# GELU of the expert scores during the attention phase: tanh on ScalarE with the polynomial and gating products on VectorE

A Trainium2 kernel in raw Bass, reviewed for correctness before it was run.

## The reference

~~~python
import jax, jax.numpy as jnp
from jax import lax
import numpy as np
D_MODEL = 1024
BATCH = 1
SEQ = 128
DEPTH = 2
DEC_BATCH = 1
DEC_SEQ = 512
PAST_LEN = 128
GRID_W = 64
HEAD_DIM = 64
FNET_GROUPS = 8
FNET_GROUP_DIM = 64
FNET_WIDTH = FNET_GROUPS * FNET_GROUP_DIM
CONV_WIDTH = 512
CONV_K = 31
ATTN_HEADS = 8
ATTN_KV_HEADS = 2
ATTN_GROUP = ATTN_HEADS // ATTN_KV_HEADS
ATTN_Q = ATTN_HEADS * HEAD_DIM
ATTN_KV = ATTN_KV_HEADS * HEAD_DIM
WIN_HEADS = 8
WIN_KV_HEADS = 2
WIN_GROUP = WIN_HEADS // WIN_KV_HEADS
WIN_Q = WIN_HEADS * HEAD_DIM
WIN_KV = WIN_KV_HEADS * HEAD_DIM
WINDOW = 128
Q_BLOCK = 128
ROPE_THETA = 10000.0
N_BRANCH = 4
IN_SIZES = (FNET_WIDTH, 2 * CONV_WIDTH, ATTN_Q, ATTN_KV, ATTN_KV, WIN_Q, WIN_KV, WIN_KV, N_BRANCH * D_MODEL)
IN_COLS = sum(IN_SIZES)
N_KEYS = 128
N_EXPERTS = N_KEYS * N_KEYS
PEER_HEADS = 8
PEER_QDIM = 256
PEER_HALF = PEER_QDIM // 2
PEER_TOPK = 16
PEER_CHUNK = 128
EPS = 1e-6
NEG_INF = -1e30
kernel_name = "hybrid_diffusion_prefix_peer_step"
def rmsnorm(x, g):
    xf = x.astype(jnp.float32)
    y = xf * lax.rsqrt(jnp.mean(jnp.square(xf), -1, keepdims=True) + EPS)
    return (y * g.astype(jnp.float32)).astype(x.dtype)
def modulation(cond, w, b):
    ada = jax.nn.silu(cond) @ w + b
    ada = ada.reshape(cond.shape[0], 1, 6, D_MODEL)
    return tuple(ada[:, :, i] for i in range(6))
def axial_rope(s):
    n_rows = s // GRID_W
    row = jnp.repeat(jnp.arange(n_rows), GRID_W).astype(jnp.float32)
    col = jnp.tile(jnp.arange(GRID_W), n_rows).astype(jnp.float32)
    n_f = HEAD_DIM // 4
    inv = 1.0 / (ROPE_THETA ** (jnp.arange(n_f, dtype=jnp.float32) / n_f))
    ang = jnp.concatenate([row[:, None] * inv, col[:, None] * inv], axis=-1)
    return jnp.cos(ang), jnp.sin(ang)
def apply_rope(x, cos, sin):
    half = HEAD_DIM // 2
    shp = (1, x.shape[1]) + (1,) * (x.ndim - 3) + (half,)
    c = cos.reshape(shp).astype(x.dtype)
    s_ = sin.reshape(shp).astype(x.dtype)
    x1, x2 = x[..., :half], x[..., half:]
    return jnp.concatenate([x1 * c - x2 * s_, x1 * s_ + x2 * c], axis=-1)
def block_attention(q, k, v, sink):
    b, sq, kvh, g, hd = q.shape
    nb = sq // Q_BLOCK
    scale = hd ** -0.5
    qb = jnp.moveaxis(q.reshape(b, nb, Q_BLOCK, kvh, g, hd), 1, 0)
    def one(qi):
        s = jnp.einsum("bqhgd,bkhd->bhgqk", qi, k).astype(jnp.float32) * scale
        if sink is not None:
            sc = jnp.broadcast_to(sink.astype(jnp.float32)[None, :, :, None, None], (b, kvh, g, Q_BLOCK, 1))
            p = jax.nn.softmax(jnp.concatenate([s, sc], axis=-1), axis=-1)[..., :-1]
        else:
            p = jax.nn.softmax(s, axis=-1)
        return jnp.einsum("bhgqk,bkhd->bqhgd", p.astype(v.dtype), v)
    o = lax.map(one, qb)
    return jnp.moveaxis(o, 0, 1).reshape(b, sq, kvh, g, hd)
def window_attention(q, k, v, k_ctx, v_ctx, sink):
    b, s, kvh, g, hd = q.shape
    nb = s // Q_BLOCK
    span = 3 * Q_BLOCK
    scale = hd ** -0.5
    pad = ((0, 0), (Q_BLOCK, Q_BLOCK), (0, 0), (0, 0))
    kp = jnp.pad(k, pad)
    vp = jnp.pad(v, pad)
    qb = jnp.moveaxis(q.reshape(b, nb, Q_BLOCK, kvh, g, hd), 1, 0)
    rel = (jnp.arange(span)[None, :] - Q_BLOCK) - jnp.arange(Q_BLOCK)[:, None]
    near = jnp.abs(rel) <= WINDOW
    sink_col = jnp.broadcast_to(sink.astype(jnp.float32)[None, :, :, None, None], (b, kvh, g, Q_BLOCK, 1))
    def one(args):
        qi, blk = args
        start = blk * Q_BLOCK
        kw = lax.dynamic_slice_in_dim(kp, start, span, axis=1)
        vw = lax.dynamic_slice_in_dim(vp, start, span, axis=1)
        kpos = start - Q_BLOCK + jnp.arange(span)
        valid = near & ((kpos >= 0) & (kpos < s))[None, :]
        s_loc = jnp.einsum("bqhgd,bkhd->bhgqk", qi, kw).astype(jnp.float32) * scale
        s_loc = jnp.where(valid, s_loc, NEG_INF)
        s_ctx = jnp.einsum("bqhgd,bkhd->bhgqk", qi, k_ctx).astype(jnp.float32) * scale
        p = jax.nn.softmax(jnp.concatenate([s_loc, s_ctx, sink_col], axis=-1), axis=-1).astype(v.dtype)
        return (jnp.einsum("bhgqk,bkhd->bqhgd", p[..., :span], vw)
                + jnp.einsum("bhgqk,bkhd->bqhgd", p[..., span:-1], v_ctx))
    o = lax.map(one, (qb, jnp.arange(nb)))
    return jnp.moveaxis(o, 0, 1).reshape(b, s, kvh, g, hd)
def fourier_mix(u):
    b, s, _ = u.shape
    ug = u.reshape(b, s, FNET_GROUPS, FNET_GROUP_DIM).astype(jnp.float32)
    f = jnp.fft.fft2(ug, axes=(1, 3), norm="ortho").real
    return f.reshape(b, s, FNET_WIDTH).astype(u.dtype)
def conformer_conv(u, w_dw, b_dw, ln_g, ln_b):
    a, gte = jnp.split(u, 2, axis=-1)
    h = a * jax.nn.sigmoid(gte)
    h = lax.conv_general_dilated(h, w_dw[:, None, :].astype(h.dtype), (1,), [(CONV_K // 2, CONV_K // 2)],
                                 dimension_numbers=("NWC", "WIO", "NWC"),
                                 feature_group_count=CONV_WIDTH) + b_dw
    hf = h.astype(jnp.float32)
    mu = jnp.mean(hf, -1, keepdims=True)
    var = jnp.mean(jnp.square(hf - mu), -1, keepdims=True)
    hn = (hf - mu) * lax.rsqrt(var + EPS) * ln_g.astype(jnp.float32) + ln_b.astype(jnp.float32)
    return jax.nn.silu(hn).astype(u.dtype)
def mixer_block(h, lp, rope, ctx_kv):
    b, s, _ = h.shape
    offs = [int(o) for o in np.cumsum(IN_SIZES)[:-1]]
    f_in, c_in, aq, ak, av, wq, wk, wv, gl = jnp.split(h @ lp["w_in"], offs, axis=-1)
    aq = rmsnorm(aq.reshape(b, s, ATTN_KV_HEADS, ATTN_GROUP, HEAD_DIM), lp["q_norm_g"])
    ak = rmsnorm(ak.reshape(b, s, ATTN_KV_HEADS, HEAD_DIM), lp["k_norm_g"])
    av = av.reshape(b, s, ATTN_KV_HEADS, HEAD_DIM)
    wq = wq.reshape(b, s, WIN_KV_HEADS, WIN_GROUP, HEAD_DIM)
    wk = wk.reshape(b, s, WIN_KV_HEADS, HEAD_DIM)
    wv = wv.reshape(b, s, WIN_KV_HEADS, HEAD_DIM)
    sink = lp["win_sink"].reshape(WIN_KV_HEADS, WIN_GROUP)
    if ctx_kv is None:
        o_attn = block_attention(aq, ak, av, None)
        o_win = block_attention(wq, wk, wv, sink)
        ctx_tensors = (ak, av, wk, wv)
    else:
        cos, sin = rope
        ka_ctx, va_ctx, kw_ctx, vw_ctx = ctx_kv
        aq, ak = apply_rope(aq, cos, sin), apply_rope(ak, cos, sin)
        wq, wk = apply_rope(wq, cos, sin), apply_rope(wk, cos, sin)
        o_attn = block_attention(aq, jnp.concatenate([ak, ka_ctx], axis=1),
                                 jnp.concatenate([av, va_ctx], axis=1), None)
        o_win = window_attention(wq, wk, wv, kw_ctx, vw_ctx, sink)
        ctx_tensors = None
    y_f = fourier_mix(f_in) @ lp["w_fourier_out"]
    y_c = conformer_conv(c_in, lp["conv_dw"], lp["conv_b"], lp["conv_ln_g"], lp["conv_ln_b"]) @ lp["w_conv_out"]
    y_a = o_attn.reshape(b, s, ATTN_Q) @ lp["w_attn_out"]
    y_w = o_win.reshape(b, s, WIN_Q) @ lp["w_win_out"]
    gates = jax.nn.sigmoid(gl.reshape(b, s, N_BRANCH, D_MODEL) + lp["b_gate"])
    merged = gates[:, :, 0] * y_f + gates[:, :, 1] * y_c + gates[:, :, 2] * y_a + gates[:, :, 3] * y_w
    return merged @ lp["w_out"], ctx_tensors
def peer_ffn(h, w_q, subkeys, u_tab, v_tab):
    b, s, d = h.shape
    hc_all = h.reshape(-1, PEER_CHUNK, d)
    def one(hc):
        q = (hc @ w_q).reshape(PEER_CHUNK, PEER_HEADS, 2, PEER_HALF)
        sc = jnp.einsum("chpd,pkd->chpk", q, subkeys).astype(jnp.float32)
        s_half, i_half = lax.top_k(sc, PEER_TOPK)
        cand = s_half[:, :, 0, :, None] + s_half[:, :, 1, None, :]
        cand_idx = i_half[:, :, 0, :, None] * N_KEYS + i_half[:, :, 1, None, :]
        cand = cand.reshape(PEER_CHUNK, PEER_HEADS, PEER_TOPK * PEER_TOPK)
        cand_idx = cand_idx.reshape(PEER_CHUNK, PEER_HEADS, PEER_TOPK * PEER_TOPK)
        top_s, top_pos = lax.top_k(cand, PEER_TOPK)
        eidx = jnp.take_along_axis(cand_idx, top_pos, axis=-1)
        gate = jax.nn.softmax(top_s, axis=-1)
        u = u_tab[eidx]
        v = v_tab[eidx]
        act = jax.nn.gelu(jnp.einsum("chkd,cd->chk", u, hc).astype(jnp.float32))
        return jnp.einsum("chk,chkd->cd", (gate * act).astype(v.dtype), v)
    return lax.map(one, hc_all).reshape(b, s, d)
def trunk_layer(x, mod, lp, rope, ctx_kv):
    sh1, sc1, g1, sh2, sc2, g2 = mod
    h = rmsnorm(x, lp["norm1_g"]) * (1 + sc1) + sh1
    mix, ctx_tensors = mixer_block(h, lp, rope, ctx_kv)
    x = x + g1 * mix
    h = rmsnorm(x, lp["norm2_g"]) * (1 + sc2) + sh2
    x = x + g2 * peer_ffn(h, lp["w_peer_q"], lp["peer_subkeys"], lp["peer_u"], lp["peer_v"])
    return x, ctx_tensors
def setup_inputs(seed: int = 0) -> dict:
    key = jax.random.key(seed)
    ks = iter(jax.random.split(key, 40))
    f32 = jnp.float32
    def nrm(shape, scale):
        return jax.random.normal(next(ks), shape, f32) * scale
    def gain(shape):
        return 1.0 + nrm(shape, 0.02)
    kv_shape = (DEC_BATCH, DEPTH, PAST_LEN, ATTN_KV_HEADS, HEAD_DIM)
    wkv_shape = (DEC_BATCH, DEPTH, PAST_LEN, WIN_KV_HEADS, HEAD_DIM)
    return {
        "x_prompt": nrm((BATCH, SEQ, D_MODEL), 1.0),
        "x_sample": nrm((DEC_BATCH, DEC_SEQ, D_MODEL), 1.0),
        "cache_attn_k": nrm(kv_shape, 1.0),
        "cache_attn_v": nrm(kv_shape, 1.0),
        "cache_win_k": nrm(wkv_shape, 1.0),
        "cache_win_v": nrm(wkv_shape, 1.0),
        "c": nrm((DEC_BATCH, D_MODEL), 1.0),
        "c_ctx": nrm((D_MODEL,), 1.0),
        "norm1_g": gain((DEPTH, D_MODEL)),
        "norm2_g": gain((DEPTH, D_MODEL)),
        "w_ada": nrm((DEPTH, D_MODEL, 6 * D_MODEL), 0.5 * D_MODEL ** -0.5),
        "b_ada": nrm((DEPTH, 6 * D_MODEL), 0.02),
        "w_in": nrm((DEPTH, D_MODEL, IN_COLS), D_MODEL ** -0.5),
        "b_gate": nrm((DEPTH, N_BRANCH, D_MODEL), 0.02),
        "w_fourier_out": nrm((DEPTH, FNET_WIDTH, D_MODEL), FNET_WIDTH ** -0.5),
        "conv_dw": nrm((DEPTH, CONV_K, CONV_WIDTH), CONV_K ** -0.5),
        "conv_b": nrm((DEPTH, CONV_WIDTH), 0.02),
        "conv_ln_g": gain((DEPTH, CONV_WIDTH)),
        "conv_ln_b": nrm((DEPTH, CONV_WIDTH), 0.02),
        "w_conv_out": nrm((DEPTH, CONV_WIDTH, D_MODEL), CONV_WIDTH ** -0.5),
        "q_norm_g": gain((DEPTH, HEAD_DIM)),
        "k_norm_g": gain((DEPTH, HEAD_DIM)),
        "w_attn_out": nrm((DEPTH, ATTN_Q, D_MODEL), ATTN_Q ** -0.5),
        "win_sink": nrm((DEPTH, WIN_HEADS), 1.0),
        "w_win_out": nrm((DEPTH, WIN_Q, D_MODEL), WIN_Q ** -0.5),
        "w_out": nrm((DEPTH, D_MODEL, D_MODEL), D_MODEL ** -0.5),
        "w_peer_q": nrm((DEPTH, D_MODEL, PEER_HEADS * PEER_QDIM), D_MODEL ** -0.5),
        "peer_subkeys": nrm((DEPTH, 2, N_KEYS, PEER_HALF), PEER_HALF ** -0.5),
        "peer_u": nrm((DEPTH, N_EXPERTS, D_MODEL), D_MODEL ** -0.5),
        "peer_v": nrm((DEPTH, N_EXPERTS, D_MODEL), PEER_HEADS ** -0.5),
        "final_norm_g": gain((D_MODEL,)),
    }
def reference(x_prompt, x_sample, cache_attn_k, cache_attn_v, cache_win_k, cache_win_v, c, c_ctx,
              norm1_g, norm2_g, w_ada, b_ada, w_in, b_gate, w_fourier_out, conv_dw, conv_b,
              conv_ln_g, conv_ln_b, w_conv_out, q_norm_g, k_norm_g, w_attn_out, win_sink, w_win_out,
              w_out, w_peer_q, peer_subkeys, peer_u, peer_v, final_norm_g):
    rope = axial_rope(x_sample.shape[1])
    xp, xs = x_prompt, x_sample
    ctx_out = []
    for l in range(DEPTH):
        lp = {
            "norm1_g": norm1_g[l], "norm2_g": norm2_g[l], "w_in": w_in[l], "b_gate": b_gate[l],
            "w_fourier_out": w_fourier_out[l], "conv_dw": conv_dw[l], "conv_b": conv_b[l],
            "conv_ln_g": conv_ln_g[l], "conv_ln_b": conv_ln_b[l], "w_conv_out": w_conv_out[l],
            "q_norm_g": q_norm_g[l], "k_norm_g": k_norm_g[l], "w_attn_out": w_attn_out[l],
            "win_sink": win_sink[l], "w_win_out": w_win_out[l], "w_out": w_out[l],
            "w_peer_q": w_peer_q[l], "peer_subkeys": peer_subkeys[l], "peer_u": peer_u[l], "peer_v": peer_v[l],
        }
        mod_ctx = modulation(c_ctx[None, :], w_ada[l], b_ada[l])
        xp, ctx_t = trunk_layer(xp, mod_ctx, lp, None, None)
        ctx_out.append(ctx_t)
        mod_lat = modulation(c, w_ada[l], b_ada[l])
        cached = (cache_attn_k[:, l], cache_attn_v[:, l], cache_win_k[:, l], cache_win_v[:, l])
        xs, _ = trunk_layer(xs, mod_lat, lp, rope, cached)
    y_prompt = rmsnorm(xp, final_norm_g)
    y_sample = rmsnorm(xs, final_norm_g)
    new_attn_k = jnp.stack([t[0] for t in ctx_out], axis=1)
    new_attn_v = jnp.stack([t[1] for t in ctx_out], axis=1)
    new_win_k = jnp.stack([t[2] for t in ctx_out], axis=1)
    new_win_v = jnp.stack([t[3] for t in ctx_out], axis=1)
    return (y_prompt, y_sample, new_attn_k, new_attn_v, new_win_k, new_win_v)
_drawn_inputs = setup_inputs
def setup_inputs(seed=0):
    import zlib
    import numpy as np
    out = dict(_drawn_inputs(seed))
    spreads = {}
    factors = {'cache_attn_k': 7.254,
     'cache_attn_v': 6.323,
     'cache_win_k': 4.402,
     'cache_win_v': 3.799,
     'norm1_g': 2.869,
     'norm2_g': 4.846,
     'b_gate': 8.0,
     'conv_b': 7.992,
     'conv_ln_g': 8.0,
     'conv_ln_b': 8.0,
     'q_norm_g': 8.0,
     'k_norm_g': 2.809,
     'win_sink': 8.0,
     'final_norm_g': 2.767}
    for name, (base, spread) in spreads.items():
        noise = np.random.default_rng([zlib.crc32(name.encode()), seed]).standard_normal(out[name].shape)
        drawn = base * np.exp(spread * noise) if base else spread * noise
        out[name] = __import__('jax').numpy.asarray(drawn.astype(out[name].dtype))
    for name, factor in factors.items():
        out[name] = (out[name] * factor).astype(out[name].dtype)
    return out
~~~

## The kernel before

This version passed the check below.

Parts that the change does not touch are left out, as marked.

~~~python
from contextlib import ExitStack
import numpy as np
import concourse.bass as bass
from concourse import mybir
F32 = mybir.dt.float32
I32 = mybir.dt.int32
U32 = mybir.dt.uint32
ALU = mybir.AluOpType
ACT = mybir.ActivationFunctionType
AX = mybir.AxisListType
P = 128
D = 1024
DEPTH = 2
KD = D // P
TILES = 5
TOK = TILES * P
LAT = TOK - P
HALF = TOK // 2
HEADS, KVH, HD = 8, 2, 64
GROUP = HEADS // KVH
UNITS = 2 * HEADS
TAPS = 31
PAD = TAPS // 2
CONV = 512
CJ = CONV // P
SPAN = P + 2 * PAD + LAT
CPAD = SPAN + 2 * PAD
EXPERTS = 16384
PH = 8
TOPK = 16
SLOTS = PH * TOPK
EPS = 1e-6
SCALE = HD ** -0.5
NEG = -1e30 / SCALE
N_MOD, N_CP, N_QP, N_MG, N_OP, N_PQ = 24, 4, 8, 32, 4, 8
AHEAD = 8
AT_CP = 0
AT_QP = AT_CP + N_CP
AT_MD = AT_QP + N_QP
AT_MG = AT_MD + N_MOD
AT_OP = AT_MG + N_MG
AT_PQ = AT_OP + N_OP
BLOCKS = AT_PQ + N_PQ
AGAIN = BLOCKS - AT_MG
LOADS = BLOCKS + AGAIN
WS = 4
def nth(l, n):
    return AHEAD + l * LOADS + n - (AHEAD if l == DEPTH - 1 and n >= AT_MG else 0)
def used(l, n):
    return WS + nth(l, n)
def ws_block(l, n):
    if n < AT_MD:
        return l * BLOCKS + N_MOD + n
    if n < AT_MG:
        m = n - AT_MD
        return l * BLOCKS + AHEAD + m if m < N_MOD - AHEAD else (l + 1) * BLOCKS + m - (N_MOD - AHEAD)
    return l * BLOCKS + n - (AGAIN if n >= BLOCKS else 0)
MODS = [[(l, q) for q in range(2, 6)] + [(l + 1, q) for q in range(2) if l + 1 < DEPTH] for l in range(DEPTH)]
MOD_AT = [{(None, -1): 0, (0, 4): 1, (0, 10): 2, (1, -1): 3, (1, 4): 4, (1, 9): 5}, {(None, -1): 0, (0, 5): 1, (1, -1): 2, (1, 6): 3}]
MOD_OUT = [{(n or 0, p + 1): j for (n, p), j in at.items()} for at in MOD_AT]
MOD_TP = [{(n or 0, p + 2): j for (n, p), j in at.items()} for at in MOD_AT]
MOD_ADD = [{(n or 0, p + 3): j for (n, p), j in at.items()} for at in MOD_AT]
SLOT_W = 2048
MG_W = 12 * P
CHUNKS = ((0, 1), (2, 3, 4))
WIDTH = tuple(len(c) * P for c in CHUNKS)
CHUNK = [c for c, tiles in enumerate(CHUNKS) for t in tiles]
PLACE = [tiles.index(t) * P for tiles in CHUNKS for t in tiles]
SPLIT = WIDTH[0]
ROW = 2 * D
DIAGS = 6
ATT_STEP = UNITS + 1
AT_MERGE = len(CHUNKS[1]) * ATT_STEP
MG_STEP = 1
AT_OUT = AT_MERGE + N_MG * MG_STEP
OUT_STEP = 4
AT_NORM = AT_OUT + len(CHUNKS[1]) * OUT_STEP
AT_ROWS = AT_NORM + len(CHUNKS[1])
AT_KEYS = AT_ROWS + len(CHUNKS[1])
KEY_STEP = 1
AT_END = AT_KEYS + UNITS * KEY_STEP
class Group:
    def __init__(self, tile, first, size, pe):
        self.tile, self.slots = tile, range(first, first + size)
        self.pe, self.dve = self.slots[:pe], self.slots[pe:]
        self.place = first % SLOTS
def groups():
    out = []
    for t in range(TILES):
        size = (2, 4)[CHUNK[t]]
        for n in range(t * SLOTS, (t + 1) * SLOTS, size):
            whole = len(out) < AT_MERGE or AT_END <= len(out) < 2 * SLOTS // 2 - 1
            out.append(Group(t, n, size, size if whole else size - 1))
    return out
GROUPS = groups()
N_GROUPS = len(GROUPS)
PE_SLOTS = [n for g in GROUPS for n in g.pe]
DVE_SLOTS = [n for g in GROUPS for n in g.dve]
PE_AT = {n: i for i, n in enumerate(PE_SLOTS)}
DVE_AT = {n: i for i, n in enumerate(DVE_SLOTS)}
PE_BY = [sum(n < (t + 1) * SLOTS for n in PE_SLOTS) for t in range(TILES)]
DVE_FIRST = {min(n for n in DVE_SLOTS if n >= t * SLOTS) for t in range(TILES)}
OPENS = [tuple(range(0, SLOTS, TOPK))] + [(0,)] * (TILES - 1)
OPENED = {(t, p): sum(map(len, OPENS[:t])) + i + 1 for t in range(TILES) for i, p in enumerate(OPENS[t])}
EARLY = 5
SELECTS = [(0, i) for i in range(4 * EARLY, 4 * PH)] + [(1, i) for i in range(4 * PH)]
SELECT_AT = [q for q in range(AT_OUT) if q >= AT_MERGE or q % 3 != 2][:len(SELECTS)]
SELECT = dict(zip(SELECT_AT, SELECTS))
HOMES = 15
FIRST = {0: "begin", 1: "queries0", 2: "queries0", 3: "queries0", 4: "queries0", 5: "queries0"}
LATER = {44: {6: "keys0"}, 104: {7: "attention", 8: "attention"}, 200: {14: "norm1"},
         240: {3: "queries1", 4: "queries1", 5: "queries1", 9: "queries1", 10: "queries1"}, 352: {11: "keys2"}, 400: {12: "keys3"},
         528: {13: "keys4"}}
KEYS_OF = {"keys0": 0, "keys2": 2, "keys3": 3, "keys4": 4}
GIVEN, LENT = 92, (3, 4, 5)
def rows_in_ring():
    homes, before, opened, free, last, fresh = [], [], [], list(FIRST), {}, dict(FIRST)
    for n in range(TILES * SLOTS):
        if n == GIVEN:
            free = [s for s in free if s not in LENT]
# ... lines 121 to 130 left out
HOME, BEFORE, OPENED_BY = rows_in_ring()
LAST_LENT = max(n for n in range(GIVEN) if HOME[n] in LENT)
TURN = [HOME[:n].count(HOME[n]) for n in range(TILES * SLOTS)]
TURNS = [HOME.count(s) for s in range(HOMES)]
GATE_ROWS = [(0, 0, 0), (0, 0, 1), (0, 1, 0), (0, 1, 1), (1, 0, 0), (1, 0, 1), (0, 1, 0), (0, 1, 1), (1, 1, 0), (1, 1, 1)]
ROWS_0 = 4
PP = {}
# ... lines 138 to 141 left out
PPW = _o
# ... lines 143 to 161 left out
SMALL = 1264
def program(nc, ws, cst, tabs, masks, ppd, cvec, rowd, fing, skd, kcd, vcd, tables, xin,
            y_out, nk_out):
    with ExitStack() as ctx:
        def sb(name, shape, dt=F32):
            return ctx.enter_context(nc.sbuf_tensor(name, shape, dt))
        def sig(name, per=1, first=0):
            return Sig(ctx.enter_context(nc.semaphore(name)), per, first)
        x = sb("x", [P, TILES, D])
        H = sb("H", [P, KD * TOK])
        hTc = [H[:, 0:KD * SPLIT].rearrange("p (k n) -> p k n", k=KD), H[:, KD * SPLIT:].rearrange("p (k n) -> p k n", k=KD)]
        A = sb("A", [P, 2560 + 1792 + 6400])
        Fin = A[:, 0:2560].rearrange("p (t n) -> p t n", t=TILES)
        V = A[:, 2560:4352].rearrange("p (b n) -> p b n", b=7)
        TM = A[:, 4352:10752].rearrange("p (t n) -> p t n", t=TILES)
        M = sb("M", [P, TILES * D])
        convh = M[:, 0:CJ * CPAD].rearrange("p (j n) -> p j n", j=CJ)
        SQ = M[:, 0:CJ * SPAN].rearrange("p (j n) -> p j n", j=CJ)
        G = M[:, 2880:4160].rearrange("p (c n) -> p c n", c=2)
        RSTD = M[:, 4192:4192 + SPAN]
        XA = x[:, 2:5, :].rearrange("p t n -> p (t n)")
        MK = M[:, 2048:2560].rearrange("p (a n) -> p a n", a=4)
        mTc = [XA[:, 0:2048].rearrange("p (k n) -> p k n", k=KD), A[:, 6912:9984].rearrange("p (k n) -> p k n", k=KD)]
        h2 = M[:, :].rearrange("p (t n) -> p t n", t=TILES)
        B = sb("B", [P, 10240 + WS * SLOT_W])
        B1, B2, W = B[:, 0:16 * SPLIT], B[:, 16 * SPLIT:10240], B[:, 10240:]
        BRc = [b.rearrange("p (b j n) -> p b j n", b=4, j=CJ) for b in (B1, B2)]
        YC = B2[:, 3072:3072 + CJ * SPAN].rearrange("p (j n) -> p j n", j=CJ)
# ... lines 190 to 195 left out
        XS = [B[:, 0:1024], B[:, 1024:2048]]
        JX = B[:, 3584:4608]
        XSc = [[A[:, 4352:5376], A[:, 5376:6400]], [B2[:, 2048:3072], B2[:, 3072:4096]]]
        JXc = [XA[:, 2048:3072], B2[:, 4096:5120]]
        AR = B[:, 2048:2048 + 2 * 256]
        AM = M[:, 3328:3584]
        R = sb("R", [P, 5376])
# ... lines 203 to 205 left out
        CS = R[:, 0:4096].rearrange("p (c t n) -> p c t n", c=2, t=4)
        C1, S1 = R[:, 4096:4224], R[:, 4224:4352]
        Pb = [R[:, 768:1408], XA[:, 0:512]]
        PT = [A[:, 0:2560].rearrange("p (i c n) -> p i c n", i=5, c=4), XA[:, 512:2560].rearrange("p (i c n) -> p i c n", i=4, c=4)]
# ... lines 210 to 216 left out
        EI = R[:, 4096:4096 + TILES * SLOTS].bitcast(I32)
        GT = R[:, 4736:4736 + TILES * SLOTS]
        T = sb("T", [P, 640])
# ... lines 220 to 222 left out
        KS = [B1[:, 2048:4096], M[:, 3072:5120], B2[:, 2048:4096], B2[:, 4096:6144], R[:, 1024:3072]]
        small = Small(A[:, 5376:5376 + SMALL])
        diag = [R[:, i * P:(i + 1) * P] for i in range(DIAGS)]
        acc = A[:, 4352:5376]
        wgt = A[:, 6640:6896]
        gdiag = [T[:, 0:512], M[:, 2560:3072]]
        dots, gel = T[:, 0:2 * SLOTS], T[:, 2 * SLOTS:4 * SLOTS]
        cs = sb("cs", [P, 4, P])
        ident, onesD, BC, BSn = [cs[:, i, :] for i in range(4)]
# ... lines 232 to 244 left out
        ps = ctx.enter_context(nc.psum_tensor("ps", [P, 8, 512], F32))
# ... lines 246 to 319 left out
        u_done = sig("u_done", N_GROUPS)
        u_act = sig("u_act", N_GROUPS)
        wgt_ok = sig("wgt_ok", N_GROUPS)
        diag_ok = sig("diag_ok", len(PE_SLOTS))
# ... lines 324 to 388 left out
        def _(pool):
            for l in range(0, DEPTH):
# ... lines 391 to 394 left out
                pool.memset(kTw[:, 5 * P:6 * P], 0.0).then_inc(pads.sem, 1)
                for n in range(TILES * SLOTS):
                    s, b = HOME[n], BEFORE[n]
                    if n % TOPK == 0:
# ... lines 399 to 418 left out
        def _(pe):
# ... lines 420 to 428 left out
            def experts(l, q):
# ... lines 430 to 435 left out
                for n in g.pe:
                    v_row = ring[HOME[n]][:, D:ROW]
                    pe.wait_ge(diag_ok.sem, diag_ok.at(l, PE_AT[n] + 1))
                    for c in range(2):
                        mm = pe.matmul(ps[:, bk + c, :], diag[PE_AT[n] % DIAGS], v_row[:, c * 512:(c + 1) * 512],
                                       start=(n % SLOTS == 0), stop=(PE_AT[n] + 1 == PE_BY[g.tile]))
                    mm.then_inc(pe_used.sem, 1)
            def mix_gates(l, c, s):
# ... lines 444 to 499 left out
            for l in range(0, DEPTH):
# ... lines 501 to 721 left out
                values(TILES - 1, TILES - 2, 1, 1)
                experts(l, AT_MERGE - 1)
                pe.wait_ge(a_on.sem, a_on.at(l, 4 * TILES))
                for s in range(N_MG):
# ... lines 726 to 728 left out
                    mix_branch(l, 1, s)
                    experts(l, AT_MERGE + s)
                pe.wait_ge(mg_m.sem, mg_m.at(l, 2 * KD))
                for i in range(len(CHUNKS[1])):
# ... lines 733 to 735 left out
                for i, t in enumerate(CHUNKS[1]):
                    experts(l, AT_NORM + i)
                    norm_transposes(l, t, TILES + t, XSc[1][i % 2], i % 2 * 2, TILES + t - 2 if i >= 2 else None)
                for i in range(len(CHUNKS[1])):
                    row_transposes(l, 1, i)
                    experts(l, AT_ROWS + i)
                pe.wait_ge(h2_ev.sem, h2_ev.at(l, TILES))
                for hp in range(UNITS):
                    queries(l, 1, hp)
                    if hp:
                        key_scores(l, 1, hp - 1)
                    experts(l, AT_KEYS + hp)
                key_scores(l, 1, UNITS - 1)
                for q in range(AT_END, N_GROUPS):
                    experts(l, q)
        @block.scalar
        def _(act):
            def roots(l, n):
                act.wait_ge(n_ssq.sem, n_ssq.at(l, n + 1))
                act.activation(s1[:, TILES:2 * TILES], s1[:, 0:TILES], ACT.Sqrt).then_inc(n_sq.sem, 1)
            def modulate(l, t, at, kind, bk):
                act.wait_ge(n_tp.sem, n_tp.at(l, at + 1))
                for k in range(KD):
                    last = act.activation(hTc[CHUNK[t]][:, k, PLACE[t]:PLACE[t] + P], ps[:, bk + k // 4, (k % 4) * P:(k % 4 + 1) * P],
                                          ACT.Identity, bias=aff[:, min(t, 1), 2 * kind + 1, k:k + 1],
                                          scale=aff[:, min(t, 1), 2 * kind, k:k + 1])
                last.then_inc(n_ht.sem, 1)
            def sigmoid(l, c, s):
                j, b, w = s // 4, s % 4, WIDTH[c]
                act.wait_ge(mg_g.sem, mg_g.at(l, c * N_MG + s + 1))
                act.wait_ge(mg_ev.sem, mg_ev.at(l, c * N_MG + s - 1))
                act.activation(SGc[c][s % 2][:, 0:w], ps[:, s % 2 * 2, 0:w], ACT.Tanh, bias=bgh[:, l, b * KD + j:b * KD + j + 1],
                               scale=0.5).then_inc(mg_sg.sem, 1)
            def row_copy(l, c, i):
                t = CHUNKS[c][i]
                act.wait_ge(h2_ps.sem, h2_ps.at(l, t + 1))
                if c:
                    act.wait_ge(ei_ok.sem, ei_ok.at(l, 2 * PH))
                act.copy(h2[:, t, :].rearrange("p (b n) -> p b n", b=2), ps[:, i % 2 * 2:i % 2 * 2 + 2, :]).then_inc(h2_ev.sem, 1)
            def score_copy(l, c, hp):
                o = hp * P
                act.wait_ge(pq_sp.sem, pq_sp.at(l, c * UNITS + hp + 1))
                if c and hp == 0:
                    act.wait_ge(tile_done.sem, tile_done.at(l, 1))
                for i, t in enumerate(CHUNKS[c]):
                    last = act.copy(KS[t][:, o:o + P], ps[:, 2 + hp % 2, i * P:(i + 1) * P])
                last.then_inc(pq_s.sem, 1)
            def query_copy(l, c, hp):
                if hp % 2:
                    act.wait_ge(w_used.sem, used(l, AT_PQ + c * AGAIN + hp // 2 + 1))
                else:
                    act.wait_ge(pq_ps.sem, pq_ps.at(l, c * UNITS // 2 + hp // 2 + 1))
                if hp >= 2:
                    act.wait_ge(pq_sp.sem, pq_sp.at(l, c * UNITS + hp - 1))
                act.copy(QSc[c][hp % 2][:, 0:WIDTH[c]], ps[:, hp % 2, 0:WIDTH[c]]).then_inc(pq_q.sem, 1)
            def experts(l, q):
                g = GROUPS[q]
                if g.place in OPENS[g.tile]:
                    heads = PH // len(OPENS[g.tile])
                    act.wait_ge(ei_ok.sem, ei_ok.at(l, g.tile * PH + g.place // TOPK + heads))
                    gates = GT[:, g.slots[0]:g.slots[0] + heads * TOPK]
                    act.activation(gates, gates, ACT.Exp).then_inc(g_exp.sem, 1)
                c, w = g.slots[0] % (2 * SLOTS), len(g.slots)
                act.wait_ge(u_done.sem, u_done.at(l, q + 1))
                act.activation(gel[:, c:c + w], dots[:, c:c + w], ACT.Gelu_apprx_tanh).then_inc(u_act.sem, 1)
                act.wait_ge(wgt_ok.sem, wgt_ok.at(l, q + 1))
                for n in g.pe:
                    p, o = PE_AT[n], n % (2 * SLOTS)
                    act.wait_ge(pe_used.sem, pe_used.at(l, p + 1 - DIAGS))
                    act.activation(diag[p % DIAGS], ident, ACT.Copy, scale=wgt[:, o:o + 1]).then_inc(diag_ok.sem, 1)
            act.sem_inc(qp_ev.sem, 4)
            act.sem_inc(fo_g.sem, 1)
            act.sem_inc(fo_o.sem, 1)
            act.sem_inc(a_exp.sem, 2)
            act.sem_inc(a_pa.sem, 1)
            act.sem_inc(rw_ev.sem, 2)
            act.sem_inc(pq_s.sem, 2)
            act.wait_ge(cst_in.sem, 7 * 16)
            act.activation(cT[:, :, 0:2], cT[:, :, 0:2], ACT.Silu).then_inc(silu_c.sem, 1)
            for l in range(0, DEPTH):
                ppl = pp[:, :, :].rearrange("p l n -> p (l n)")
                def par(name, i):
                    return ppl[:, bass.ds(l * PPW + (PP[name][0] + i), 1)]
                roots(l, 0)
                act.wait_ge(aff_ok.sem, aff_ok.at(l, 1))
                for t in range(TILES):
                    modulate(l, t, t, 0, 4 + t % 2 * 2)
                for j in range(CJ):
                    act.wait_ge(w_used.sem, used(l, AT_CP + j + 1))
                    act.wait_ge(cp_ev.sem, cp_ev.at(l, j - 1))
                    bk = (j % 2) * 4 + 2
                    act.activation(G[:, j % 2, 0:SPLIT], ps[:, bk, 0:SPLIT], ACT.Sigmoid)
                    act.activation(G[:, j % 2, SPLIT:TOK], ps[:, bk + 1, 0:TOK - SPLIT], ACT.Sigmoid).then_inc(cp_sg.sem, 1)
                act.wait_ge(pads.sem, pads.at(l, 1))
                for c in range(N_QP):
                    for t in range(TILES):
                        g = c * TILES + t
                        if t < TILES - 1:
                            act.wait_ge(qp_ps.sem, qp_ps.at(l, c * (TILES - 1) + t + 1))
                        else:
                            act.wait_ge(w_used.sem, used(l, AT_QP + c + 1))
                        src = ps[:, g % 4, 0:256]
                        if c < 4:
                            o = (0, 256, 640, 896)[c]
                            last = act.copy(TM[:, t, o:o + 256], src)
                        elif c == 4:
                            act.copy(TM[:, t, 512:640], src[:, 0:P])
                            last = act.copy(TM[:, t, 1152:1280], src[:, P:2 * P])
                        elif c == 5:
                            last = act.copy(V[:, t, :], src)
                        else:
                            last = act.copy(Fin[:, t, (c - 6) * 256:(c - 5) * 256], src)
                        last.then_inc(qp_ev.sem, 1)
                    if c == 6:
                        act.wait_ge(kq_s.sem, kq_s.at(l, 1))
                        act.activation(nrm[1], nrm[0], ACT.Sqrt).then_inc(kq_r.sem, 1)
                act.wait_ge(cp_ev.sem, cp_ev.at(l, CJ))
                for j in range(CJ):
                    if j == 1:
                        act.wait_ge(ln_d.sem, ln_d.at(l, 1))
                        act.activation(SQ, YC, ACT.Square).then_inc(ln_sq.sem, 1)
                    if j == 3:
                        act.wait_ge(ln_v.sem, ln_v.at(l, 1))
                        act.activation(RSTD, RSTD, ACT.Sqrt).then_inc(ln_sr.sem, 1)
                    act.wait_ge(fo_ps.sem, fo_ps.at(l, j + 1))
                    if j:
                        act.wait_ge(fo_ops.sem, fo_ops.at(l, j))
                    for c in range(2):
                        act.copy(G[:, c, P:TOK], ps[:, 4 + 2 * c, :])
# ... lines 865 to 870 left out
                for j in range(CJ):
                    gap = 2 * PAD
                    act.activation(BRc[0][:, 1, j, 0:P], YC[:, j, 0:P], ACT.Silu, bias=par("lb", j), scale=par("lg", j))
                    act.activation(BRc[0][:, 1, j, P:SPLIT], YC[:, j, P + gap:SPLIT + gap], ACT.Silu,
                                   bias=par("lb", j), scale=par("lg", j))
                    last = act.activation(BRc[1][:, 1, j, :], YC[:, j, SPLIT + gap:SPAN], ACT.Silu,
                                          bias=par("lb", j), scale=par("lg", j))
                last.then_inc(ln_o.sem, 1)
                act.wait_ge(kt_ps.sem, kt_ps.at(l, 1))
# ... lines 880 to 889 left out
                def attention(n, t):
# ... lines 891 to 900 left out
                    def exps(p):
# ... lines 902 to 911 left out
                        if y:
                            u = 2 * i + s
                            act.activation(sm[:, 3, 1:2], nsink[:, u:u + 1], ACT.Exp, bias=sm[:, 1, 1:2], scale=-1.0)
                        act.activation(dst, src, ACT.Exp, bias=sm[:, 1, y:y + 1], scale=SCALE,
                                       accum_out=sm[:, 2, y:y + 1]).then_inc(a_exp.sem, 1)
                    def pt_copy(p):
# ... lines 918 to 948 left out
                def gate_rows(i):
                    act.wait_ge(rw_ps.sem, rw_ps.at(l, i + 1))
                    v, side, half = GATE_ROWS[i]
                    act.activation(rows_at[i][:, half * 512:(half + 1) * 512], ps[:, 4 + i % 2, :],
                                   ACT.Copy, scale=float(CONV) * (1.0 if v else 0.5)).then_inc(rw_ev.sem, 1)
                for s in range(N_MG):
                    sigmoid(l, 0, s)
# ... lines 956 to 971 left out
                for s in range(N_MG):
                    sigmoid(l, 1, s)
                    if s + ROWS_0 < len(GATE_ROWS):
                        gate_rows(s + ROWS_0)
                    experts(l, AT_MERGE + s)
                for q in range(AT_OUT, AT_NORM):
                    experts(l, q)
# ... lines 979 to 996 left out
        def _(v):
# ... lines 998 to 1000 left out
            def means(ssq):
                v.drain()
                v.tensor_scalar(out=s1[:, 0:TILES], in0=s1[:, 2 * TILES:3 * TILES], scalar1=1.0 / D, scalar2=EPS,
                                op0=ALU.mult, op1=ALU.add).then_inc(ssq.sem, 1)
            def inverse_roots(sq, at_sq):
                v.wait_ge(sq.sem, at_sq)
# ... lines 1007 to 1023 left out
            for l in range(0, DEPTH):
# ... lines 1025 to 1035 left out
                def add_bias(lm, q, at):
                    for h in range(2):
                        v.tensor_tensor(out=ad5[:, q, h], in0=psv[:, at + h * P:at + (h + 1) * P]
                                        .rearrange("p (s c) -> p s c", s=WS)[:, :, 0:2], in1=bias_of(lm, q, h), op=ALU.add)
                def modulation():
                    v.wait_ge(w_used.sem, WS + AHEAD)
# ... lines 1042 to 1055 left out
                def affine(lm, part):
# ... lines 1057 to 1059 left out
                    for s in range(2):
                        v.scalar_tensor_tensor(out=aff[:, s, 2 * part, :], in0=adaT[:, (1 + 3 * part) * KD:(2 + 3 * part) * KD, s],
                                               scalar=1.0, in1=gain, op0=ALU.add, op1=ALU.mult)
                        v.tensor_copy(aff[:, s, 2 * part + 1, :], adaT[:, 3 * part * KD:(3 * part + 1) * KD, s])
                    v.drain().then_inc(aff_ok.sem, 1)
# ... lines 1065 to 1091 left out
                for j in range(CJ):
                    v.tensor_scalar(out=YC[:, j, :], in0=convh[:, j, 0:SPAN], scalar1=par("cw", j * TAPS),
                                    scalar2=par("cb", j), op0=ALU.mult, op1=ALU.add)
                chf = M[:, 0:CJ * CPAD]
                for k in range(1, TAPS):
                    v.drain()
                    for j in range(CJ):
                        v.scalar_tensor_tensor(out=YC[:, j, :], in0=chf[:, bass.ds(k + j * CPAD, SPAN)],
                                               scalar=ppl[:, bass.ds(l * PPW + k + (PP["cw"][0] + j * TAPS), 1)],
                                               in1=YC[:, j, :], op0=ALU.mult, op1=ALU.add)
                v.drain().then_inc(cv_y.sem, 1)
                v.wait_ge(qp_ev.sem, qp_ev.at(l, 5 * TILES))
                tmf = A[:, 4352:10752]
                NH = HEADS + KVH
                def heads_of(t, lo=0, hi=NH):
                    return tmf[:, bass.ds(t * 1280 + lo * HD, (hi - lo) * HD)].rearrange("p (h d) -> p h d", d=HD)
                for t in range(TILES):
                    sq = T[:, :].rearrange("p (h d) -> p h d", d=HD)
                    v.tensor_tensor(out=sq, in0=heads_of(t), in1=heads_of(t), op=ALU.mult)
                    v.drain()
                    v.tensor_reduce(out=nrm[2][:, t * NH:(t + 1) * NH], in_=sq, axis=AX.X, op=ALU.add)
                    v.drain()
                v.tensor_scalar(out=nrm[0], in0=nrm[2], scalar1=1.0 / HD, scalar2=EPS, op0=ALU.mult, op1=ALU.add)\
                    .then_inc(kq_s.sem, 1)
                v.wait_ge(kq_r.sem, kq_r.at(l, 1))
# ... lines 1117 to 1127 left out
                for t in range(0, TILES - 1):
                    for part in range(2):
# ... lines 1130 to 1140 left out
                        v.drain()
                        v.tensor_tensor(out=heads, in0=heads, in1=sw, op=ALU.add)
                v.drain().then_inc(kq_ok.sem, 1)
                h = SPAN // 2
# ... lines 1145 to 1150 left out
                v.tensor_scalar(out=RSTD.rearrange("p (b n) -> p b n", b=2), in0=ps[:, 2:4, 0:h], scalar1=EPS, scalar2=None,
                                op0=ALU.add).then_inc(ln_v.sem, 1)
                v.wait_ge(ln_sr.sem, ln_sr.at(l, 1))
                v.reciprocal(RSTD, RSTD)
# ... lines 1155 to 1158 left out
                def attention(n, t):
# ... lines 1160 to 1181 left out
                    def inverse(p):
# ... lines 1183 to 1185 left out
                        if y:
                            v.tensor_tensor(out=sm[:, 5, 1:2], in0=total, in1=sm[:, 3, 1:2], op=ALU.add)
                            total = sm[:, 5, 1:2]
                            v.drain()
# ... lines 1190 to 1217 left out
                def mix(c, s):
# ... lines 1219 to 1222 left out
                    v.wait_ge(w_used.sem, used(l, AT_MG + c * AGAIN + s + 1))
                    v.scalar_tensor_tensor(out=to, in0=SGc[c][s % 2][:, 0:w], scalar=1.0, in1=ps[:, bk, 0:w], op0=ALU.add, op1=ALU.mult)\
                        .then_inc(mg_ev.sem, 1)
                    last = v.drain()
                    if s % 4:
                        v.tensor_tensor(out=dst, in0=dst, in1=to, op=ALU.add)
                        last = v.drain()
                    if s % 4 == 3:
                        last.then_inc(mg_m.sem, 1)
                def mixed(c, i):
# ... lines 1233 to 1239 left out
                    v.drain()
                    v.tensor_tensor(out=x[:, t, :], in0=x[:, t, :], in1=to, op=ALU.add)
                    v.drain()
                    square_sum(t, to)
                    v.drain()
                def score_copy(c, hp):
                    v.wait_ge(pq_s.sem, pq_s.at(l, c * UNITS + hp + 1))
                def top16(values, work, val, idx):
                    rows = range(len(values))
                    for r in rows:
                        v.max(val[r][:, 0:8], values[r])
                    v.drain()
                    for r in rows:
                        v.max_index(idx[r][:, 0:8], val[r][:, 0:8], values[r])
                    v.drain()
                    for r in rows:
                        v.match_replace(work[r], val[r][:, 0:8], values[r], -3e38)
                    v.drain()
                    for r in rows:
                        v.max(val[r][:, 8:16], work[r])
                    v.drain()
                    for r in rows:
                        v.max_index(idx[r][:, 8:16], val[r][:, 8:16], work[r])
                    v.drain()
                def half_tops(w, t, h):
                    top16([KS[t][:, (2 * h + c) * P:(2 * h + c + 1) * P] for c in range(2)], [w.hs[:, 0:P], w.hs[:, P:2 * P]],
                          [w.sv[:, c, :] for c in range(2)], [w.si[:, c, :] for c in range(2)])
                def pair_tops(w, t, h):
                    v.tensor_copy(w.sf, w.si)
                    v.tensor_tensor(out=w.cand.rearrange("p (a b) -> p a b", a=TOPK),
                                    in0=w.sv[:, 0, :].unsqueeze(2).broadcast_to([P, TOPK, TOPK]),
                                    in1=w.sv[:, 1, :].unsqueeze(1).broadcast_to([P, TOPK, TOPK]), op=ALU.add)
                    v.drain()
                    top16([w.cand], [w.cand], [w.tv], [w.ti])
                full = [P, 2, TOPK, TOPK]
                def places(w, t, h):
                    v.tensor_scalar(out=GT[:, bass.ds(t * SLOTS + h * TOPK, TOPK)], in0=w.tv, scalar1=w.tv[:, 0:1], scalar2=None,
                                    op0=ALU.subtract)
                    v.tensor_scalar(out=w.pu[:, 0, :], in0=w.ti, scalar1=TOPK * (TOPK - 1), scalar2=None, op0=ALU.bitwise_and)
                    v.tensor_scalar(out=w.pu[:, 1, :], in0=w.ti, scalar1=TOPK - 1, scalar2=None, op0=ALU.bitwise_and)
                    v.drain()
                    v.tensor_copy(w.pf, w.pu)
                    v.drain()
                    v.tensor_tensor(out=w.EQ, in0=w.pf.unsqueeze(3).broadcast_to(full),
                                    in1=io[:, 0:2 * TOPK].rearrange("p (c a) -> p c a", c=2).unsqueeze(2).broadcast_to(full),
                                    op=ALU.is_equal)
                    v.drain()
                def numbers(w, t, h):
                    v.tensor_tensor(out=w.EQ, in0=w.EQ, in1=w.sf.unsqueeze(2).broadcast_to(full), op=ALU.mult)
                    v.drain()
                    v.tensor_reduce(out=w.ef, in_=w.EQ, axis=AX.X, op=ALU.add)
                    v.drain()
                    v.scalar_tensor_tensor(out=w.er, in0=w.ef[:, 0, :], scalar=float(P), in1=w.ef[:, 1, :], op0=ALU.mult, op1=ALU.add)
                    v.drain()
                    v.tensor_scalar(out=EI[:, bass.ds(t * SLOTS + h * TOPK, TOPK)], in0=w.er,
                                    scalar1=io[:, bass.ds(l + 2 * TOPK, 1)], scalar2=None, op0=ALU.add)
                    v.drain().then_inc(ei_ok.sem, 1)
                parts = (half_tops, pair_tops, places, numbers)
                def select(t, i):
                    if i < 4 * PH:
                        parts[i % 4](small, t, i // 4)
                def products(q):
                    g = GROUPS[q]
                    for n in g.slots:
                        s, o = HOME[n], n % (2 * SLOTS)
                        u_row = ring[s][:, 0:D]
                        v.wait_ge(got[s].sem, got[s].at(l, (TURN[n] + 1) * 16))
                        v.scalar_tensor_tensor(out=u_row, in0=u_row, scalar=1.0, in1=h2[:, g.tile, :], op0=ALU.mult,
                                               op1=ALU.mult, accum_out=dots[:, o:o + 1])
                    v.drain().then_inc(u_done.sem, 1)
                def gates(g):
                    heads = PH // len(OPENS[g.tile])
                    v.wait_ge(g_exp.sem, g_exp.at(l, OPENED[g.tile, g.place]))
                    e3 = GT[:, g.slots[0]:g.slots[0] + heads * TOPK].rearrange("p (h k) -> p h k", h=heads)
                    total, inverse = s2[:, 0:heads], s2[:, PH:PH + heads]
                    v.tensor_reduce(out=total, in_=e3, axis=AX.X, op=ALU.add)
                    v.drain()
                    v.reciprocal(inverse, total)
                    v.drain()
                    v.tensor_tensor(out=e3, in0=e3, in1=inverse.unsqueeze(2).broadcast_to([P, heads, TOPK]), op=ALU.mult)
                    v.drain()
                def weights(q):
                    g = GROUPS[q]
                    n, c, w = g.slots[0], g.slots[0] % (2 * SLOTS), len(g.slots)
                    v.wait_ge(u_act.sem, u_act.at(l, q + 1))
                    v.tensor_tensor(out=wgt[:, c:c + w], in0=gel[:, c:c + w], in1=GT[:, n:n + w], op=ALU.mult)
                    v.drain().then_inc(wgt_ok.sem, 1)
                def sums(q):
                    g = GROUPS[q]
                    for n in g.dve:
                        v_row, o = ring[HOME[n]][:, D:ROW], n % (2 * SLOTS)
                        if n in DVE_FIRST:
                            last = v.tensor_scalar(out=acc, in0=v_row, scalar1=wgt[:, o:o + 1], scalar2=None, op0=ALU.mult)
                        else:
                            v.wait_ge(dve_used.sem, dve_used.at(l, DVE_AT[n]))
                            last = v.scalar_tensor_tensor(out=acc, in0=v_row, scalar=wgt[:, o:o + 1], in1=acc, op0=ALU.mult,
                                                          op1=ALU.add)
                        last.then_inc(dve_used.sem, 1)
                def residual(t):
                    v.drain()
                    v.wait_ge(pe_used.sem, pe_used.at(l, PE_BY[t]))
                    v.wait_ge(rw_ev.sem, rw_ev.at(l, 10))
                    a2 = acc.rearrange("p (b n) -> p b n", b=2)
                    v.tensor_tensor(out=a2, in0=a2, in1=ps[:, 6 - (t % 2) * 2:8 - (t % 2) * 2, :], op=ALU.add)
                    v.drain()
                    v.tensor_tensor(out=acc, in0=acc, in1=g2c[min(t, 1)], op=ALU.mult)
                    v.drain()
                    xt = x[:, t, :]
                    v.tensor_tensor(out=xt, in0=xt, in1=acc, op=ALU.add)
                    v.drain()
                    square_sum(t, acc)
                    v.drain().then_inc(tile_done.sem, 1)
                def weighed(q):
                    g = GROUPS[q]
                    if g.tile and g.place == len(g.slots):
                        residual(g.tile - 1)
                    if q:
                        sums(q - 1)
                    if g.place in OPENS[g.tile]:
                        gates(g)
                    if q in SELECT:
                        select(*SELECT[q])
                    weights(q)
                def experts(q):
                    products(q)
                    weighed(q)
                attention(0, None)
                attention(1, 0)
                gate_diagonals(0)
                for s in range(N_MG):
                    mix(0, s)
                    if s % 4 == 2 and s // 4 + 1 < ROWS_0:
                        gate_diagonals(s // 4 + 1)
                v.wait_ge(rw_ev.sem, rw_ev.at(l, ROWS_0))
                for i in range(len(CHUNKS[0])):
                    mixed(0, i)
                v.wait_ge(nk_done.sem, nk_done.at(l, 64))
                means(n_ssq)
                inverse_roots(n_sq, n_sq.at(l, 2))
                for i, t in enumerate(CHUNKS[0]):
                    normed(l, t, XSc[0][i % 2], TILES + t - 2 if i >= 2 else None)
                for h in range(PH):
                    score_copy(0, 2 * h)
                    score_copy(0, 2 * h + 1)
                    v.drain()
                    if h < EARLY:
                        for i in range(4):
                            select(0, h * 4 + i)
                for n in CHUNKS[1]:
                    attention(n, n - 1)
                gate_diagonals(ROWS_0)
                for s in range(N_MG):
                    if s:
                        mix(1, s - 1)
                    experts(AT_MERGE + s)
                    if s + ROWS_0 + 1 < len(GATE_ROWS):
                        gate_diagonals(s + ROWS_0 + 1)
# ... lines 1397 to 1468 left out
def kernel(**inp):
# ... lines 1470 to 1507 left out
    args = [nc.dram_tensor(k, a.shape, F32, kind="ExternalInput").ap() for k, a in arrays.items()]
    y = nc.dram_tensor("y", (TOK, D), F32, kind="ExternalOutput").ap()
    nk = nc.dram_tensor("nk", (4 * DEPTH * P, P), F32, kind="ExternalOutput").ap()
# ... lines 1511 to 1515 left out
~~~

## The change

During the chunk-1 attention phase ScalarE alternates between softmax Exp and the experts' Gelu, which belong to different activation-table sets. For the groups with `q < AT_MERGE`, the change spells out the tanh form of GELU so that ScalarE only needs Tanh, which shares a set with Exp. VectorE prepares `x + 0.044715 x^3` in `gel` and ScalarE takes `tanh(0.79788 * inner)` in place. VectorE then forms `(1 + tanh) * (0.5 * x * gate)`, with the second factor computed before it waits for ScalarE. Later groups keep the single Gelu activation.

~~~diff
--- before.py
+++ after.py
@@ -31,8 +31,9 @@
 SLOTS = PH * TOPK
 EPS = 1e-6
 SCALE = HD ** -0.5
 NEG = -1e30 / SCALE
+GELU_CUBE, GELU_SCALE = 0.044715, 0.7978845608028654
 N_MOD, N_CP, N_QP, N_MG, N_OP, N_PQ = 24, 4, 8, 32, 4, 8
 AHEAD = 8
 AT_CP = 0
 AT_QP = AT_CP + N_CP
@@ -796,9 +797,12 @@
                     gates = GT[:, g.slots[0]:g.slots[0] + heads * TOPK]
                     act.activation(gates, gates, ACT.Exp).then_inc(g_exp.sem, 1)
                 c, w = g.slots[0] % (2 * SLOTS), len(g.slots)
                 act.wait_ge(u_done.sem, u_done.at(l, q + 1))
-                act.activation(gel[:, c:c + w], dots[:, c:c + w], ACT.Gelu_apprx_tanh).then_inc(u_act.sem, 1)
+                if q < AT_MERGE:
+                    act.activation(gel[:, c:c + w], gel[:, c:c + w], ACT.Tanh, scale=GELU_SCALE).then_inc(u_act.sem, 1)
+                else:
+                    act.activation(gel[:, c:c + w], dots[:, c:c + w], ACT.Gelu_apprx_tanh).then_inc(u_act.sem, 1)
                 act.wait_ge(wgt_ok.sem, wgt_ok.at(l, q + 1))
                 for n in g.pe:
                     p, o = PE_AT[n], n % (2 * SLOTS)
                     act.wait_ge(pe_used.sem, pe_used.at(l, p + 1 - DIAGS))
@@ -1305,8 +1309,15 @@
                         u_row = ring[s][:, 0:D]
                         v.wait_ge(got[s].sem, got[s].at(l, (TURN[n] + 1) * 16))
                         v.scalar_tensor_tensor(out=u_row, in0=u_row, scalar=1.0, in1=h2[:, g.tile, :], op0=ALU.mult,
                                                op1=ALU.mult, accum_out=dots[:, o:o + 1])
+                    if q < AT_MERGE:
+                        c, w = g.slots[0] % (2 * SLOTS), len(g.slots)
+                        dot, inner = dots[:, c:c + w], gel[:, c:c + w]
+                        v.drain()
+                        v.scalar_tensor_tensor(out=inner, in0=dot, scalar=GELU_CUBE, in1=dot, op0=ALU.mult, op1=ALU.mult)
+                        v.drain()
+                        v.scalar_tensor_tensor(out=inner, in0=inner, scalar=1.0, in1=dot, op0=ALU.add, op1=ALU.mult)
                     v.drain().then_inc(u_done.sem, 1)
                 def gates(g):
                     heads = PH // len(OPENS[g.tile])
                     v.wait_ge(g_exp.sem, g_exp.at(l, OPENED[g.tile, g.place]))
@@ -1320,10 +1331,18 @@
                     v.drain()
                 def weights(q):
                     g = GROUPS[q]
                     n, c, w = g.slots[0], g.slots[0] % (2 * SLOTS), len(g.slots)
-                    v.wait_ge(u_act.sem, u_act.at(l, q + 1))
-                    v.tensor_tensor(out=wgt[:, c:c + w], in0=gel[:, c:c + w], in1=GT[:, n:n + w], op=ALU.mult)
+                    if q < AT_MERGE:
+                        dot = dots[:, c:c + w]
+                        v.scalar_tensor_tensor(out=dot, in0=dot, scalar=0.5, in1=GT[:, n:n + w], op0=ALU.mult, op1=ALU.mult)
+                        v.drain()
+                        v.wait_ge(u_act.sem, u_act.at(l, q + 1))
+                        v.scalar_tensor_tensor(out=wgt[:, c:c + w], in0=gel[:, c:c + w], scalar=1.0, in1=dot, op0=ALU.add,
+                                               op1=ALU.mult)
+                    else:
+                        v.wait_ge(u_act.sem, u_act.at(l, q + 1))
+                        v.tensor_tensor(out=wgt[:, c:c + w], in0=gel[:, c:c + w], in1=GT[:, n:n + w], op=ALU.mult)
                     v.drain().then_inc(wgt_ok.sem, 1)
                 def sums(q):
                     g = GROUPS[q]
                     for n in g.dve:
~~~

## The check

The check is the build for the chip, then a run in the instruction-level simulator with its race detector on. The run must end, and the outputs must be finite and agree with the reference within bounds. The ways it can end:

A. it passes
B. a data race: two accesses to the same memory (SBUF, PSUM or DRAM) that nothing orders, a PSUM bank conflict among them
C. a semaphore race: a wait that different increments can meet, or an increment or clear that is not ordered with a wait and can change what the wait sees
D. deadlock or hang: instructions wait on each other for ever, whether the build finds the cycle, the simulator stops, or the run times out
E. NaN or inf turns up in an output or on the way
F. wrong values: finite, but they differ from the reference by more than the check allows
G. a read of memory that was never written or still holds another tile's data, or an access out of bounds
H. the build refuses the kernel: no space, an operand or instruction that the hardware rules do not allow, or a check of the builder such as low-precision accumulation
I. the chip stops the program with an error

## The review, before the run

**Range of the new path.** `AT_MERGE = len(CHUNKS[1]) * ATT_STEP` is 3 × 17 = 51. Tile 0 is cut into 64 groups of two slots, so q 0..50 is all tile 0, slots 0..101. These groups use `dots` in T[:, 0:102] and `gel` in T[:, 256:358]. ScalarE's `experts`, VectorE's `products` and VectorE's `weights` all branch on the same Python `q`, so the engines cannot disagree about the path.

**`gel`, the riskiest buffer, because it gains a writer.** VectorE now writes it in `products(q)`. `v.drain().then_inc(u_done.sem, 1)` follows the second write. ScalarE waits `u_done.at(l, q + 1)`, does Tanh in place and increments `u_act`. VectorE waits `u_act.at(l, q + 1)` before reading. This is a closed chain.

Among the expert groups, the columns were last used by tile 4 of the previous layer, since slots 512..613 modulo 256 are 0..101. ScalarE's write there was already waited for through `u_act`, and the reader was VectorE itself. Tile 2 reuses them later in this layer, and ScalarE has by then passed `wgt_ok` for the tile-0 group, so VectorE's read is over.

**`dots`.** It now lives until `weights` and is overwritten there by `0.5 * dot * gate`. On this path ScalarE no longer reads `dots`, so that overwrite has no foreign reader. ScalarE's older reads, from tile 4 of the previous layer, are closed by `u_act`.

**Overlays on T.** `gdiag[0] = T[:, 0:512]` covers both buffers. PE's chunk-0 reads of gate diagonals are finished when VectorE passes `v.wait_ge(rw_ev.sem, rw_ev.at(l, ROWS_0))`, ahead of attention for tiles 2..4. That order already protected VectorE's earlier writes to `dots`. Any chunk-0 query buffer in T would be closed by the `pq_s` waits in `score_copy`. Some T aliases are in omitted lines. One spanning only the `gel` half, and previously ordered only by ScalarE's waits, would be the remaining exposure; this deserves the least trust.

**VectorE read-after-write.** The Trainium skill's "VectorE: DVE Perf Modes" page warns that back-to-back dependent VectorE instructions can read stale data. Here explicit drains separate the `accum_out` writes from the cube term, the cube term from the `+1` step, and the halved product from the final multiply. The last drain carries `wgt_ok`.

**`GT` read before the `u_act` wait.** `weighed` runs `gates(g)` first. That waits `g_exp` for the head's opening group and ends in a drain. Groups 1..7 of each head follow in program order. `select` writes other heads: head 5 is selected by q = 4 and first used at q = 40.

**`wgt`.** It is still written after `u_act.at(l, q + 1)`, so ScalarE's older diagonal reads precede it, as before. `sums` has no work for these groups because their `g.dve` is empty.

**Semaphores and progress.** Each group still gives one `u_done`, one `u_act` and one `wgt_ok`, over 224 groups per layer. The wait moved behind two VectorE instructions that depend on nothing ScalarE has yet to do. There is no new cycle.

**Numerics.** `jax.nn.gelu` defaults to the tanh approximation. Operand order `(in0 op0 scalar) op1 in1` gives `(0.044715x)x`, then `(·+1)x`, then `(0.5x)g`, then `(tanh+1)·0.5xg`, which is the reference formula times the gate. Scores of a few tens give a cubic in the thousands, so fp32 does not overflow and tanh saturates to ±1. Cancellation for very negative x gives 0, within tolerance.

**Operands.** All are fp32 SBUF [128, 2] slices with matching partitions. In-place outputs coincide exactly with inputs. Tanh with an immediate scale is already used in `sigmoid`. The skill's "ScalarE: Activation LUTs" page lists tanh beside exp in one set, so the table choice is sound.

Chances: A 92%, B 3%, C 0.5%, D 1%, E 0.5%, F 1.5%, G 0.5%, H 0.8%, I 0.2%.

Forecast: A.

## The result

The version passed the check. It also gave the right result on a Trainium2 chip.

## Which parts matter

Each of these was run through the same check:

- the change without its part at lines 800 to 800 (from `act.activation(gel[:, c:c + w], dots[:, c:c + w], ACT.Gelu_apprx_tanh)`) of the kernel before: failed with a data race ("RaceCondition: Single-core race (core 0) / WRITE(T) without proper synchronization with prior op READ(T) which is Activation instruction #346, but this WRITE is only synchronized with Activation instructions through #345. / Prior Instruction I-16316 : ACT Activation wait:S[u_done]>=1 out=[dt.float32@T_set+256:[[640, 128], [1, 2]]] in=[dt.float32@T_set:[[640, 128], [1, 2]], 0, 1, 0] func=ActivationFunctionType.Gelu_apprx_tanh  update:S[u_act]++1")
- the change without its part at lines 1309 to 1309 (from `v.drain().then_inc(u_done.sem, 1)`) of the kernel before: gave wrong values ("output 0 (1, 128, 1024): relative error 3.897e-01 (under 2e-2 is asked for); farthest at (0, 19, 646): 2.261589288711548 for -7.462192058563232 / output 1 (1, 512, 1024): relative error 9.397e-05 (under 2e-2 is asked for); farthest at (0, 180, 615): -3.6321301460266113 for -3.60151743888855 / output 2 (1, 2, 128, 2, 64): relative error 1.523e-01 (under 2e-2 is asked for); farthest at (0, 1, 39, 0, 21): -0.501550018787384 for -3.60983943939209")
- the change without its part at lines 1324 to 1325 (from `v.wait_ge(u_act.sem, u_act.at(l, q + 1))`) of the kernel before: gave wrong values ("output 0 (1, 128, 1024): relative error 4.385e-01 (under 2e-2 is asked for); farthest at (0, 44, 795): 12.752411842346191 for 1.3979370594024658 / output 1 (1, 512, 1024): relative error 9.397e-05 (under 2e-2 is asked for); farthest at (0, 180, 615): -3.6321301460266113 for -3.60151743888855 / output 2 (1, 2, 128, 2, 64): relative error 1.812e-01 (under 2e-2 is asked for); farthest at (0, 1, 39, 0, 21): 1.6507678031921387 for -3.60983943939209")

## Why

**The `dots` overwrite, decided by a run.** In `weights`, VectorE now writes `out=dot, in0=dot, scalar=0.5` before `v.wait_ge(u_act.sem, u_act.at(l, q + 1))`. At that point VectorE has not waited for this group's ScalarE activation, since `u_done` runs from VectorE to ScalarE. The write relies on ScalarE not reading `dots` for these groups: its instruction is `act.activation(gel[:, c:c + w], gel[:, c:c + w], ACT.Tanh, scale=GELU_SCALE)`.

With the ScalarE part left out, the Gelu still read `dots`, and the detector stopped the run. The operation not waited for is "wait:S[u_done]>=1", with input at T columns 0:2 and output at T+256, which is group 0. VectorE was ordered only "through #345". For group 0 the code issues the gates' Exp directly before this activation, and VectorE's `gates` waits on `g_exp`, so #345 fits that Exp.

**`gel`, which now has two writers.** VectorE writes it twice, and then `v.drain().then_inc(u_done.sem, 1)` releases ScalarE. ScalarE works in place and increments `u_act`, and VectorE reads the tanh in `gel` only after waiting for that. Among the expert groups, these columns were last used by tile 4 of the previous layer, whose `u_act` and `wgt_ok` waits both engines have passed. The complete version ran with the race detector on, so the aliases of T in the omitted lines raised nothing either.

**The inner polynomial, decided by a run.** Without the part in `products`, ScalarE takes Tanh of whatever `gel` already held. The run ended with finite wrong values, "relative error 3.897e-01" on output 0, and no race. The old bytes were ordered and merely meaningless.

**The final product, decided by a run.** Without the part in `weights`, the old multiply gives `tanh * gate` and loses both `1 + tanh` and the factor `0.5 * x`. Output 0 is off by "4.385e-01".

**The range.** In both wrong-value runs output 1 stays at "9.397e-05". The new path covers q 0..50, which are two-slot groups of tile 0, the prompt tile. The latent tiles never take it. Output 2 is wrong at depth index 1, as expected when layer 0's prompt rows feed layer 1's keys.

So the three parts stand or fall together. The same Python test, `q < AT_MERGE`, is written in each of them; a different bound in one place could leave some groups with half of the formula (not run).

**Numerics.** `(0.044715x)x`, then `(· + 1)x`, then tanh with scale 0.79788, then `(tanh + 1)(0.5 x g)` is the tanh form that `jax.nn.gelu` uses by default, times the gate.

**Not settled.** Removing any of the new drains was not run, nor was placing the halving before `gates(g)`. No timing is shown, so whether table switches were saved is open. The error figures of the complete version are not printed either.

## On a chip

The result states that this version was also right on a Trainium2 chip, so no wrong answer showed there for the inputs that were run. A simulator pass alone would have left open the table behind Tanh: the Trainium skill's "ScalarE: Activation LUTs" page says that a function missing from the active set gives a smooth wrong result with no fault, though the compiler back end normally places the needed load. Any gain in speed rests on nothing shown.

## The review in hindsight

The forecast was right. The deciding step was "On this path ScalarE no longer reads `dots`, so that overwrite has no foreign reader", and the run without the ScalarE part failed with that read against a write to T, which the message does not name further and which fits that overwrite. The counts also hold: q 0..50, all in tile 0, and 224 groups per layer. Output 1, within bounds and with the same error in both wrong-value runs, agrees with the range.

One small flaw is in the ranking. The review called `gel` "the riskiest buffer" and gave `dots` a short paragraph. `gel` is closed in both directions by `u_done` and `u_act`. The overwrite of `dots` comes before the `u_act` wait and rests on ScalarE's choice of operand, and the one detected race among the runs fits it.

## What to carry to other kernels

When a new write is placed ahead of a wait on another engine, list every other engine's reads and writes of that buffer that may still be in flight. Here the early write to `dots` needed ScalarE's input to have moved to `gel`, and leaving that one part out produced a race at once. When one formula is split over two engines, check that every part switches on the same condition, because a half-switched formula can also end in finite wrong values with no race reported.
